# A change to a kernel

A Trainium2 kernel in raw Bass. Each change is traced through the code before it is run; then its result is given, and at the end why.

## The inputs

From the reference program:

~~~python
D_MODEL = 1024
BATCH = 1
SEQ = 256
DEPTH = 1
MEM_LEN = 256
HEAD_DIM = 128
ATTN_HEADS = 6
ATTN_KV_HEADS = 2
ATTN_GROUP = ATTN_HEADS // ATTN_KV_HEADS
WINDOW = 128
BLOCK = 128
ROPE_DIM = HEAD_DIM // 4
ROPE_THETA = 500000.0
LRU_WIDTH = 768
LRU_BLOCKS = 6
LRU_BLOCK_W = LRU_WIDTH // LRU_BLOCKS
CONV_WIDTH = 4
CONV_LEFT = CONV_WIDTH // 2
LRU_C = 8.0
MEM_HEADS = 4
N_BRANCH = 3
PEER_HEADS = 8
PEER_KEYS = 128
PEER_EXPERTS = PEER_KEYS * PEER_KEYS
PEER_QDIM = 256
PEER_HALF = PEER_QDIM // 2
PEER_TOPK = 16
PEER_CHUNK = 128
EPS = 1e-6
NEG_INF = -1e30
ATTN_Q_W = ATTN_HEADS * HEAD_DIM
ATTN_KV_W = ATTN_KV_HEADS * HEAD_DIM
MEM_Q_W = MEM_HEADS * HEAD_DIM
GATE_W = N_BRANCH * D_MODEL
IN_W = ATTN_Q_W + 2 * ATTN_KV_W + 2 * LRU_WIDTH + MEM_Q_W + GATE_W
DEPTH_2 = 2
CHUNK = 64
HEAD_DIM_2 = 64
N_MIX_HEADS = D_MODEL // HEAD_DIM_2
SELF_HEADS = N_MIX_HEADS - MEM_HEADS
SWA_KV_HEADS = 3
SWA_GROUP = SELF_HEADS // SWA_KV_HEADS
WINDOW_CHUNKS = WINDOW // CHUNK
def setup_inputs(seed=0):
    out = dict(first_inputs(seed))
    for name, value in second_inputs(seed + 1).items():
        if name != "x":
            out[name + "_2"] = value
    return out
def setup_inputs(seed=0):
    import zlib
    import numpy as np
    out = dict(_drawn_inputs(seed))
    spreads = {}
    factors = {'g_mix': 2.704,
     'g_mem': 7.698,
     'gate_b': 7.988,
     'attn_sink': 64.0,
     'lru_br': 22.965,
     'lru_bi': 16.587,
     'attn_sinks_2': 8.0,
     'b_router_2': 6.066,
     'g_ffn': 8.0}
    for name, (base, spread) in spreads.items():
        noise = np.random.default_rng([zlib.crc32(name.encode()), seed]).standard_normal(out[name].shape)
        drawn = base * np.exp(spread * noise) if base else spread * noise
        out[name] = __import__('jax').numpy.asarray(drawn.astype(out[name].dtype))
    for name, factor in factors.items():
        out[name] = (out[name] * factor).astype(out[name].dtype)
    return out
~~~

## The kernel

This version passes the check below. Parts that the changes do not touch are left out, as marked.

~~~python
import math
from contextlib import ExitStack
import numpy as np
import concourse.bass as bass
from concourse import mybir
F32, I32, U32, R32 = mybir.dt.float32, mybir.dt.int32, mybir.dt.uint32, mybir.dt.float32r
ALU, ACT, AX = mybir.AluOpType, mybir.ActivationFunctionType, mybir.AxisListType
P = 128
S, D = 256, 1024
TILES, KD = S // P, D // P
HALVES = D // 512
EPS, LN_EPS = 1e-6, 1e-5
NEG = -1e30
THETA = 500000.0
AH, AKV, HD = 6, 2, 128
GROUP = AH // AKV
LW, LB = 768, 6
CONV = 4
MH = 4
PH, PK, TOPK = 8, 128, 16
PICKS = PH * TOPK
SH, SKV, MH2, HD2 = 12, 3, 4, 64
# ... lines 23 to 28 left out
N_IN = 50
LAG = 3
RING, UNIT = 6, KD * 512
BANKS = 8
UV = 8
# ... lines 34 to 41 left out
CONST = {}
# ... lines 43 to 48 left out
def constants():
    c = np.zeros((P, N_CONST), np.float32)
    def put(name, value):
        at, n = CONST[name]
# ... lines 53 to 69 left out
    put("rot2", rotation(HD2, HD2 // 4))
    put("iota", np.broadcast_to(np.arange(P), (P, P)))
    put("freq1", freqs(HD, HD // 4))
    put("freq2", freqs(HD2, HD2 // 4))
# ... lines 74 to 79 left out
class Plan:
    def __init__(self):
        self.products, self.nth, self.bank, self.freed = [], {}, {}, {}
        self.count = {"vector": 0, "scalar": 0}
        self.units, self.unit = [], {}
        self.loaded = [0] * RING
        self.at = 0
    def product(self, name, by):
        self.bank[name] = len(self.products) % BANKS
        self.products.append(name)
# ... lines 90 to 97 stand in the diff
        self.unit[name] = (slot, self.loaded[slot])
        self.at += 1
def make_plan():
    pl = Plan()
    pr = pl.product
    heads = []
    def transposed(tag):
        for k in range(KD):
            pr((tag, k), "scalar")
    def attention(kinds):
# ... lines 108 to 110 left out
        for i in range(n + LAG):
            if i < n:
                pr(("S", base + i), "vector")
            if 2 <= i < n + 2:
                pr(("T", base + i - 2), "scalar")
            if i >= LAG:
                pr(("V", base + i - LAG), "vector")
# ... lines 118 to 121 left out
    for t in range(TILES):
        pr(("vm", t), "scalar")
    transposed("hT")
    for c in range(C_V):
        pr(("in", c), "scalar")
        if c >= 1:
            pr(("rope", c - 1), "vector")
    for t in range(TILES):
        pr(("v", t), "scalar")
        if t == 0:
            pr(("rope", C_V - 1), "vector")
    for c in range(C_XL, N_IN):
        pr(("in", c), "scalar")
    pl.att1 = attention([("self1", h) for h in range(AH)] + [("mem1", h) for h in range(MH)])
    for d in range(2):
        for b in range(LB):
            pr(("lru", d, b), "scalar")
    for br in range(3):
        for c in range(KD):
            pr(("merge", br, c), "vector")
    for t in range(TILES):
# ... lines 143 to 156 stand in the diff
    transposed("x2T")
    pl.att2 = []
    for layer in range(2):
        if layer:
            memory2(layer)
        nk = SKV if layer == 0 else SH // 2
        for c in range(SH // 2 + nk):
            pr(("in2", layer, c), "scalar")
            if c >= 1:
                if layer == 0:
                    pr(("rope2", c - 1), "vector")
        if layer == 0:
            pr(("rope2", SH // 2 + nk - 1), "vector")
        for t in range(TILES):
            for h in range(1 + layer):
                pr(("v2", layer, t, h), "scalar")
        for c in range(2):
            pr(("qm2", layer, c), "scalar")
        if layer == 1:
            pr(("forget",), "vector")
        kind = ("swa", "fox")[layer]
        pl.att2.append(attention([(kind, h) for h in range(SH)] + [("mem2", h) for h in range(MH2)]))
# ... lines 179 to 193 left out
    pl.heads = heads
    return pl
def two_blocks(nc, a):
    pl = make_plan()
    ctx = ExitStack()
    sem = lambda name: ctx.enter_context(nc.semaphore(name))
    placed = ExitStack()
    taken = []
    def sb(name, n, dt=F32):
        taken.append(n)
        return placed.enter_context(nc.sbuf_tensor(name, [P, n], dt))
    def cols_of(w, c0, n):
        return w.rearrange("(k p) n -> p k n", p=P)[:, :, c0:c0 + n]
    def rows_of(w, k0, nk):
        return w.rearrange("(k p) n -> p k n", p=P)[:, k0:k0 + nk, :]
    for u in range(2):
        pl.add_unit(("mem_kv", u), [(0, KD, 512, cols_of(a["w_mem_kv"][0], 512 * u, 512))],
                    [("km", MH - 1), ("vm", TILES - 1)][u])
    for u in range(13):
        n = min(512, N_IN * P - 512 * u)
        last = ("in", min(4 * u + 3, N_IN - 1)) if u != 2 else ("in", 11)
        pl.add_unit(("w_in", u), [(0, KD, n, cols_of(a["w_in"][0], 512 * u, n))], last)
    pl.add_unit("lru_w", [(0, 12, P, a["lru_wr"][0].rearrange("d h c e -> c (d h) e")),
                          (12 * P, 12, P, a["lru_wi"][0].rearrange("d h c e -> c (d h) e"))], ("lru", 1, LB - 1))
    for br, (name, nk) in enumerate((("p_attn", AH), ("p_lru", LB), ("p_mem", MH))):
        for u in range(2):
# ... lines 220 to 228 stand in the diff
        w = a["w_swa"] if layer == 0 else a["w_in_fox_2"][0]
        width = w.shape[1] // P * P
        for u in range(-(-width // 512)):
            n = min(512, width - 512 * u)
            if layer == 0:
                last = (("in2", 0, 3), ("in2", 0, 7), ("v2", 0, 1, 0), ("qm2", 0, 1))[u]
            else:
                last = (("in2", 1, 3), ("in2", 1, 7), ("in2", 1, 11), ("v2", 1, 1, 0), ("qm2", 1, 1))[u]
            pl.add_unit(("w_in2", layer, u), [(0, KD, n, cols_of(w, 512 * u, n))], last)
        for u in range(HALVES):
            pl.add_unit(("w_out2", layer, u), [(0, KD, 512, cols_of(a["w_out_2"][layer], 512 * u, 512))],
# ... lines 240 to 242 left out
    pl.at += -pl.at % RING
# ... lines 244 to 246 left out
    assert N_EU % RING == 0
    e_loaded, per_expert = [], [0] * RING
# ... lines 249 to 279 left out
    slot = lambda s: ring[:, s * UNIT:(s + 1) * UNIT]
    const = sb("constants", N_CONST)
    cols = sb("columns", N_COLS)
    C = lambda name: const[:, CONST[name][0]:sum(CONST[name])]
    col = lambda name, i=0, n=1: cols[:, COLS[name][0] + i:COLS[name][0] + i + n]
    ident = C("ident")
    tok = lambda ap: ap.rearrange("p (t n) -> p t n", t=TILES)
    x_tok = tok(sb("x_tok", TILES * D)[:, :])
    actT_flat = sb("actT", KD * S)
    actT = actT_flat[:, :].rearrange("p (k s) -> p k s", k=KD)
# ... lines 290 to 322 left out
    pq = area(2 * PH * S, S)
    sc = area(TILES * 2 * PH * PK).rearrange("p (t c k) -> p t c k", t=TILES, k=PK)
    diag = area(TOPK * P, P)
    idx_u, idx_v, gate_st, u_dot, u_act, pick_w = (area(TILES * TOPK, TOPK, dt) for dt in (I32, I32, None, None, None, None))
    find, find_less = area(2 * PK, PK), area(2 * PK, PK)
    top_v, top_u, top_f = area(2 * TOPK, TOPK), area(2 * TOPK, TOPK, U32), area(2 * TOPK, TOPK)
    cand, cand_less = area(TOPK * TOPK), area(TOPK * TOPK)
    best, best_u, best_z, best_e = area(TOPK), area(TOPK, None, U32), area(TOPK), area(TOPK)
# ... lines 331 to 338 stand in the diff
    attention_scratch()
    mem2T = region[:, REGION - KD * S:REGION].rearrange("p (k s) -> p k s", k=KD)
    q2, qm2 = area(SH // 2 * S, S), area(2 * S, S)
    kz = area(SH * S, S)
    assert top[0] <= 7 * S + 4 * PH * S
    v2 = area(TILES * SH * HD2, SH * HD2)
# ... lines 345 to 347 left out
    kmz, vm2 = area(MH2 * S, S), area(TILES * MH2 * HD2, MH2 * HD2)
    ffT = region[:, 0:FC * S].rearrange("p (f s) -> p f s", f=FC)
    silu_ff = region[:, FC * S:(FC + 2) * S].rearrange("p (b s) -> p b s", b=2)
    assert (FC + 2) * S <= top[0] <= REGION - KD * S
    N_HI = HIS * UNIT // 2
# ... lines 353 to 357 left out
    ye = area(D)
# ... lines 359 to 364 left out
    ones, before = area(P), area(P)
# ... lines 366 to 382 left out
    psum = ctx.enter_context(nc.psum_tensor("psum", [P, BANKS, 512], F32))
    weight_in = [sem(f"weight_in{s}") for s in range(RING)]
    product_ready = sem("product_ready")
    freed = {"vector": sem("freed_by_vector"), "scalar": sem("freed_by_scalar")}
    x_in, const_in, mem_in, pos_in, mem2_in = (sem(n) for n in ("x_in", "const_in", "mem_in", "pos_in", "mem2_in"))
# ... lines 388 to 399 left out
    u_in, v_in = [sem(f"u_in{k}") for k in range(UV)], [sem(f"v_in{k}") for k in range(UV)]
    dots_done, gelu_done, weights_done, diag_done = (sem(n) for n in ("dots_done", "gelu_done", "pick_weights_done", "diag_done"))
    v_used = sem("v_used")
    zeros_ready, forget_exp, forget_e, cum_ready = (sem(n) for n in ("zeros_ready", "forget_exp", "forget_e", "cum_ready"))
# ... lines 404 to 411 left out
    for layer in range(2):
# ... lines 413 to 416 left out
    def wait_product(eng, name):
        eng.wait_ge(product_ready, pl.nth[name])
        return psum[:, pl.bank[name], :]
    def wait_freed(eng, name):
        by, n = pl.freed[name]
        eng.wait_ge(freed[by], n)
    def wait_row(eng, i):
        eng.wait_ge(row_in[i % 2], 16 * (i // 2 + 1))
        return rows[:, i % 2, :]
    class Own:
        def __init__(self, eng, s):
            self.eng, self.s, self.n = eng, s, 0
        def __call__(self, ins):
            self.n += 1
            ins.then_inc(self.s, 1)
# ... lines 432 to 444 stand in the diff
        E_BANK["ge", n] = 4 + n % 2
    for n in range(N_SUM):
        E_BANK["sum", n] = n
    for h in range(HALVES):
        E_BANK["gather", h], E_BANK["y", h] = 4 + h, 6 + h
    e_by = lambda j: "vector" if j[0] in ("up", "ge", "gather", "sum") else "scalar"
    e_at = lambda j, over: E_ORDER[over].index(j)
    e_read = {over: {by: [j for j in E_ORDER[over] if j in E_BANK and e_by(j) == by] for by in ("vector", "scalar")} for over in (False, True)}
    e_nth = lambda j, over: e_read[over][e_by(j)].index(j) + 1
    e_n = {by: len(js) for by, js in e_read[False].items()}
    def e_before(j, over):
        same = [i for i in E_ORDER[over] if E_BANK.get(i) == E_BANK[j]]
        at = same.index(j)
        return (same[at - 1], False) if at else (same[-1], True)
    def halves(i, words):
# ... lines 460 to 463 left out
        return words[:, 0:n * D].rearrange("p (k n) -> p k n", n=D)[:, :, 512 * h:512 * h + 512]
    piece = lambda i: halves(i, slot(i // 2 % RING))
    low_of = lambda i: halves(i, slots_low[i // 2 % RING])
# ... lines 467 to 471 left out
    def wait_split(eng, s, what, b, over):
        eng.wait_ge(s, b * N_SPLIT + N_SPLIT + E_SPLITS[over].index(what) + 1)
    def turn_before(what, b, over):
        return b - 1 if what in FIRST + GATHERED and not over else b
    def each_expert(eng, body, skip):
        with eng.Fori(0, NE - 1) as e:
            body(e, e, False)
        body(NE - 1, NE - 1, False)
        eng.wait_ge(routed, 1)
        with eng.Fori(0, NE) as e:
            n = eng.value_load(count_i[0:1, bass.ds(e, 1)], min_val=0, max_val=S)
            with eng.If(n > P):
                body(e, e + NE, True)
            with eng.Else():
                skip(e + NE)
# ... lines 487 to 493 stand in the diff
        sp.dma_start(cols[:, :], a["columns"]).then_inc(const_in, 16)
        sp.dma_start(x_tok[:, :, :], a["x"][0].rearrange("(t p) n -> p t n", p=P)).then_inc(x_in, 16)
        for n, (name, s, loads, _, before) in enumerate(pl.units):
            if n in peer_slots:
                sp.wait_ge(*((dots_done, DOTS0 + STEPS * TOPK) if s in U_SLOTS else (v_used, USED0 + STEPS * TOPK)))
            elif before is not None:
                if before[0] == "ff_out_used":
                    sp.wait_ge(ff_out_used, before[1] + 1)
                else:
                    sp.wait_ge(product_ready, pl.nth[before])
            for at, nk, n, src in loads:
                sp.dma_start(slot(s)[:, at:at + nk * n].rearrange("p (k n) -> p k n", k=nk), src).then_inc(weight_in[s], 16)
        sp.wait_ge(product_ready, pl.nth["out2", 1, TILES - 1, HALVES - 1])
        def expert_loads(e, b, over):
            one = slice(e, e + 1) if isinstance(e, int) else bass.ds(e, 1)
            for j in range(N_EU):
                s = j % RING
                if j >= RING:
                    sp.wait_ge(e_product, b * N_EP + N_EP + last_use(j - RING, over) + 1)
                elif over:
                    sp.wait_ge(e_product, b * N_EP + N_EP)
                else:
                    sp.wait_ge(e_product, b * N_EP + last_use(j - RING + N_EU, over) + 1)
                if j < FC // 2:
                    w = a["w_exp_in_2"][0][one, :, :].rearrange("e (k p) n -> p (e k) n", p=P)
                    for half in range(2):
                        sp.dma_start(slot(s)[:, half * 8 * S:(half + 1) * 8 * S].rearrange("p (k n) -> p k n", k=KD),
                                     w[:, :, half * FF + S * j:half * FF + S * (j + 1)]).then_inc(weight_in[s], 16)
# ... lines 522 to 528 left out
        def skip(b):
            for s in range(RING):
                sp.wait_ge(weight_in[s], b * per_expert[s] + pl.loaded[s])
                sp.sem_inc(weight_in[s], per_expert[s])
# ... lines 533 to 537 left out
    def _(pool):
        own = Own(pool, pool_step)
        pool.dma_start(pos_i, a["positions"][0].partition_broadcast(P)).then_inc(pos_in, 16)
        def load_row(i):
# ... lines 542 to 544 left out
            src = a[name[0]][name[1]] if isinstance(name, tuple) else (a[name] if name == "g_final" else a[name][0])
            pool.dma_start(rows[:, i % 2, :], src.partition_broadcast(P)).then_inc(row_in[i % 2], 16)
        for i in range(4):
            load_row(i)
# ... lines 549 to 555 stand in the diff
            pool.wait_ge(dots_done, s * TOPK + k + 1)
            pool.sem_inc(gathers, 1)
            pool.indirect_dma_start(u_ring[:, k % UV, :], None, a["peer_u"][0],
                                    bass.IndirectOffsetOnAxis(idx_u[:, t, k:k + 1], 0)).then_inc(u_in[k % UV], 16)
        def gather_v(s, t, k):
            if k == 0:
                pool.wait_ge(v_index, s + 1)
            pool.wait_ge(v_used, USED0 + s * TOPK + k - UV + 1)
            pool.sem_inc(gathers, 1)
            pool.indirect_dma_start(v_ring[:, k % UV, :], None, a["peer_v"][0],
# ... lines 566 to 577 stand in the diff
    def _(act):
        own = Own(act, scalar_step)
        def give(ins, name):
            ins.then_inc(freed["scalar"], 1)
            assert pl.freed[name] == ("scalar", give.n + 1), name
            give.n += 1
        give.n = 0
        def copy_out(name, dst, func=ACT.Copy, n=None, **kw):
            src = wait_product(act, name)
            n = n or dst.free_size()
            src = src[:, 0:n]
            if len(dst.shape) == 3:
                src = src.rearrange("p (a b) -> p a b", b=dst.shape[2])
            give(act.activation(dst, src, func, **kw), name)
# ... lines 592 to 648 left out
        for c in range(C_G, N_IN):
            copy_out(("in", c), gates[:, c - C_G, :], ACT.Sigmoid, bias=col("gate_b", c - C_G))
# ... lines 651 to 654 left out
        for d in range(2):
            if d:
                act.wait_ge(lru_done, 1)
            for b in range(LB):
                bank = wait_product(act, ("lru", d, b))
                act.activation(lru_ri[:, b, 0, :], bank[:, 0:S], ACT.Sigmoid, bias=col("lru_br", d * LB + b))
                give(act.activation(lru_ri[:, b, 1, :], bank[:, S:2 * S], ACT.Sigmoid, bias=col("lru_bi", d * LB + b)),
                     ("lru", d, b))
            act.wait_ge(freed["scalar"], pl.freed[("lru", d, LB - 1)][1])
            for b in range(LB):
                own(act.activation(lru_a[:, b, :], lru_ri[:, b, 0, :], ACT.Exp, scale=sp_e[:, d * LB + b:d * LB + b + 1]))
                act.activation(lru_ri[:, b, 0, :], lru_ri[:, b, 0, :], ACT.Tanh,
                               scale=sp_p[:, d * LB + b:d * LB + b + 1]).then_inc(lru_at, 1)
            for b in range(LB):
                act.wait_ge(lru_sq_in, d * LB + b + 1)
# ... lines 670 to 707 stand in the diff
                if c < SH // 2:
                    copy_out(name, q2[:, c, :])
                elif layer == 0:
                    if c >= SH // 2 + 2:
                        act.wait_ge(rope_ready, C_V + c - 1)
                    copy_out(name, k_raw[:, c % 2, :])
# ... lines 714 to 720 stand in the diff
                if layer == 0:
                    copy_out(("v2", 0, t, 0), v2[:, t, 0:2 * SKV * HD2])
                else:
                    copy_out(("v2", 1, t, 0), v2[:, t, 0:512])
                    copy_out(("v2", 1, t, 1), v2[:, t, 512:SH * HD2])
            for c in range(2):
                copy_out(("qm2", layer, c), qm2[:, c, :])
# ... lines 728 to 748 left out
        def split(what, b, over):
# ... lines 750 to 754 left out
            else:
                src, dst = piece(n), hi_of(n)
                if n % 2 == 0:
                    u = n // 2
                    turn = b if over or n >= HIS else b + 1
                    act.wait_ge(weight_in[u % RING], turn * per_expert[u % RING] + pl.loaded[u % RING] + e_loaded[u])
                if n >= HIS or not over:
                    act.wait_ge(e_product, b * N_EP + N_EP + e_at(piece_end((n - HIS) % N_PIECE), over) + 1)
            act.activation(dst, src, ACT.Copy).then_inc(e_hi, 1)
        def turned_selection(b, over):
            bank = wait_e(("pickT", 0), b, over)[:, 0:TILES * P]
            act.activation(pickT[:, :, :], bank.rearrange("p (t s) -> p t s", t=TILES), ACT.Copy).then_inc(e_freed["scalar"], 1)
        def expert(e, b, over):
# ... lines 768 to 782 left out
            y_out = lambda h: act.activation(ye[:, 512 * h:512 * h + 512], wait_e(("y", h), b, over), ACT.Copy).then_inc(e_freed["scalar"], 1)
# ... lines 784 to 792 left out
            if isinstance(b, int):
                act.wait_ge(e_hi, b * N_SPLIT + N_SPLIT + E_SPLITS[over].index(FIRST[0]))
                act.sem_inc(e_hi, HIS)
# ... lines 796 to 798 left out
        def skip(b):
            act.wait_ge(e_freed["scalar"], b * e_n["scalar"] + e_n["scalar"])
            act.sem_inc(e_freed["scalar"], e_n["scalar"])
            act.wait_ge(e_silu, b * (FC // 2))
            act.sem_inc(e_silu, FC // 2)
            act.wait_ge(e_hi, b * N_SPLIT + N_SPLIT)
            act.sem_inc(e_hi, N_SPLIT)
        act.sem_inc(e_freed["scalar"], HALVES)
        act.sem_inc(e_hi, N_SPLIT - HIS - HALVES)
# ... lines 808 to 813 left out
    def _(pe):
        def begin(name):
            i = pl.nth[name] - 1
            if i >= BANKS:
                wait_freed(pe, pl.products[i - BANKS])
            return psum[:, pl.bank[name], :]
        def end(ins, name):
            assert pl.nth[name] == end.n + 1, name
            end.n += 1
            ins.then_inc(product_ready, 1)
        end.n = 0
        def unit(name, nk, n, at=0):
            s, count = pl.unit[name]
            pe.wait_ge(weight_in[s], count)
            return slot(s)[:, at:at + nk * n].rearrange("p (k n) -> p k n", k=nk)
        def transposes(tag, src, nth):
            pe.wait_ge(normed, 2 * nth)
# ... lines 831 to 835 left out
        def feature_major(name, w, c, src, nk):
            bank = begin(name)
            for k in range(nk):
                ins = pe.matmul(bank[:, 0:S], w[:, k, c * P:(c + 1) * P], src[:, k, :], start=(k == 0), stop=(k == nk - 1))
            end(ins, name)
# ... lines 841 to 845 left out
        def turn(name, rot, src, after):
            wait_freed(pe, after)
# ... lines 848 to 897 left out
        for c in range(C_XL, N_IN):
            feature_major(("in", c), unit(("w_in", c // 4), KD, 512 if c < 48 else 256), c % 4, actT, KD)
# ... lines 900 to 903 left out
        wr, wi = unit("lru_w", 12, P), unit("lru_w", 12, P, 12 * P)
# ... lines 905 to 911 left out
        for br, (name, nk, src) in enumerate((("p_attn", AH, qa), ("p_lru", LB, gl), ("p_mem", MH, qm))):
            if br == 1:
                pe.wait_ge(lru_done, 2)
            for c in range(KD):
                feature_major(("merge", br, c), unit((name, c // 4), nk, 512), c % 4, src, nk)
        pe.wait_ge(merged, KD)
        for t in range(TILES):
            for h in range(HALVES):
# ... lines 920 to 931 stand in the diff
                                    start=True, stop=True)
                end(ins, ("sc", t, g))
        def memory2(layer):
            w = unit(("mem_kv2", layer), KD, 512)
            for c in range(2):
# ... lines 937 to 957 stand in the diff
        transposes("x2T", x_tok, 4)
        wait_freed(pe, ("x2T", KD - 1))
        for layer in range(2):
            if layer:
                memory2(layer)
# ... lines 963 to 966 left out
            for c in range(SH // 2 + nk):
                feature_major(("in2", layer, c), unit(("w_in2", layer, c // 4), KD, 512), c % 4, actT, KD)
                if c >= 1 and layer == 0:
                    turn(("rope2", c - 1), "rot2", raw(c - 1), ("in2", 0, c - 1))
            if layer == 0:
                turn(("rope2", SH // 2 + nk - 1), "rot2", raw(SH // 2 + nk - 1), ("in2", 0, SH // 2 + nk - 1))
                for t in range(TILES):
                    token_major(("v2", 0, t, 0), unit(("w_in2", 0, 2), KD, 512), t, P, 3 * P, actT)
                for c in range(2):
                    feature_major(("qm2", 0, c), unit(("w_in2", 0, 3), KD, 256), c, actT, KD)
# ... lines 977 to 1030 left out
        pe.sem_inc(e_product, e_at(GATHERED[0], False))
# ... lines 1032 to 1035 left out
        bank = begin(("place",))
# ... lines 1037 to 1042 left out
        wait_freed(pe, ("place",))
# ... lines 1044 to 1054 left out
        def gather_tokens(b, over):
            pe.wait_ge(picked, b + 2)
            for j in GATHERED:
                bank = psum[:, E_BANK[j], :] if isinstance(b, int) and b < 0 else bank_of(j, b, over)
                for k in range(4):
                    at = (4 * j[1] + k) * P
# ... lines 1061 to 1070 left out
        def expert(e, b, over):
# ... lines 1072 to 1075 left out
            for j in Y:
# ... lines 1077 to 1086 left out
                if i < 2 * N_UP:
                    n, half = divmod(i, 2)
# ... lines 1089 to 1118 left out
        def skip(b):
            pe.wait_ge(e_product, b * N_EP + N_EP)
            pe.sem_inc(e_product, N_EP)
        gather_tokens(-1, False)
        pe.wait_ge(e_product, e_at(GATHERED[-1], False) + 1)
        pe.sem_inc(e_product, N_SUM)
# ... lines 1125 to 1127 left out
    def _(dve):
        own = Own(dve, vector_step)
        def give(ins, name, wait=False):
            ins.then_inc(freed["vector"], 1)
            assert pl.freed[name] == ("vector", give.n + 1), name
            give.n += 1
            if wait:
                dve.wait_ge(freed["vector"], give.n)
        give.n = 0
        n_square, n_normed, n_row, n_angle, n_rope = [0], [0], [0], [0], [0]
        def tell(ins, s, count, wait=False):
# ... lines 1139 to 1142 left out
        def rms_norm(src, dst):
# ... lines 1144 to 1153 left out
            dve.sem_inc(row_used, 1)
        rms_junk = work[:, 0, :]
        def layer_norm():
# ... lines 1157 to 1161 left out
            dve.sem_inc(square_ready, 1)
# ... lines 1163 to 1173 left out
            dve.sem_inc(row_used, 2)
# ... lines 1175 to 1191 left out
        def rope(name, raw, after, outs=None):
# ... lines 1193 to 1195 left out
            wait_freed(dve, after)
# ... lines 1197 to 1205 left out
        def attention(base, n, out):
            for i in range(n + LAG):
                if i < n:
# ... lines 1209 to 1213 left out
                    scale = HD ** -0.5 if kind in ("self1", "mem1") else SCALE2
# ... lines 1215 to 1250 left out
        dve.sem_inc(row_used, 1)
        rope_tables(0)
        dve.wait_ge(x_in, 16)
        dve.wait_ge(product_ready, pl.nth[("memT", KD - 1)])
# ... lines 1255 to 1257 left out
        dve.wait_ge(product_ready, pl.nth[("hT", KD - 1)])
# ... lines 1259 to 1283 left out
        for d in range(2):
# ... lines 1285 to 1302 left out
            dve.sem_inc(lru_done, 1)
        for br in range(3):
            for c in range(KD):
                bank = wait_product(dve, ("merge", br, c))[:, 0:S]
                if br == 0:
                    give(dve.tensor_tensor(gates[:, c, :], gates[:, c, :], bank, ALU.mult), ("merge", br, c), True)
                else:
                    gg = gates[:, br * KD + c, :]
                    give(dve.tensor_tensor(gg, gg, bank, ALU.mult), ("merge", br, c), True)
                    ins = dve.tensor_tensor(gates[:, c, :], gates[:, c, :], gg, ALU.add)
# ... lines 1313 to 1315 left out
                        ins.then_inc(merged, 1)
        for t in range(TILES):
            for h in range(HALVES):
                bank = wait_product(dve, ("out1", t, h))
# ... lines 1320 to 1329 stand in the diff
                n[0] += 1
                ins.then_inc(search_step, 1)
                if wait:
                    wait_steps()
            def wait_steps():
                dve.wait_ge(search_step, s * N_SEARCH + n[0])
            def wait_turn():
                n[0] += 1
                dve.sem_inc(search_step, 1)
            head = bass.ds((s - t), 2) if not isinstance(s, int) else slice(s - t, s - t + 2)
            step(dve.tensor_copy(find, sc[:, t, head, :]))
            wait_turn()
            step(dve.max(top_v[:, 0, 0:8], find[:, 0, :]), False)
            step(dve.max(top_v[:, 1, 0:8], find[:, 1, :]))
            wait_turn()
            for x in range(2):
                step(dve.match_replace(find_less[:, x, :], top_v[:, x, 0:8], find[:, x, :], -3.0e38), False)
                step(dve.max_index(top_u[:, x, 0:8], top_v[:, x, 0:8], find[:, x, :]), x == 1)
            wait_turn()
            step(dve.max(top_v[:, 0, 8:16], find_less[:, 0, :]), False)
# ... lines 1350 to 1363 left out
            dve.sem_inc(best_ready, 1)
# ... lines 1365 to 1374 left out
            dve.sem_inc(search_done, 1)
            dve.wait_ge(best_exp, s + 1)
            step(dve.reciprocal(den[:, 0:1], esum[:, 0:1]))
            step(dve.tensor_scalar(gate_st[:, t, :], best_e, den[:, 0:1], None, ALU.mult))
            assert n[0] == N_SEARCH
        N_SEARCH = 34
        def peer_step(dots, total, search):
            if total is not None:
                s, t = total
                dve.wait_ge(v_used, USED0 + (s - 1) * TOPK)
                dve.tensor_copy(idx_v[:, t, :], idx_u[:, t, :]).then_inc(v_index, 1)
                dve.wait_ge(gelu_done, s + 1)
                dve.tensor_tensor(pick_w[:, t, :], u_act[:, t, :], gate_st[:, t, :], ALU.mult).then_inc(weights_done, 1)
                dve.wait_ge(v_index, s + 1)
                dve.wait_ge(weights_done, s + 1)
            if search is not None:
                search_for(*search)
            if dots is not None:
                s, t = dots
                for k in range(TOPK):
# ... lines 1395 to 1417 stand in the diff
        dve.wait_ge(root_ready, n_square[0])
        own(dve.reciprocal(rstd, rstd))
        row = wait_row(dve, n_row[0])
        n_row[0] += 1
        for t in range(TILES):
            tell(dve.scalar_tensor_tensor(x_tok[:, t, :], x_tok[:, t, :], rstd[:, t:t + 1], row, ALU.mult, ALU.mult), normed, n_normed, True)
        dve.sem_inc(row_used, 1)
        for layer in range(2):
# ... lines 1426 to 1432 stand in the diff
                        rope(("rope2", c), q2[:, c, :], ("in2", 0, c))
                    else:
                        j = 2 * (c - SH // 2)
                        rope(("rope2", c), k_raw[:, c % 2, :], ("in2", 0, c), (kz[:, j, :], kz[:, j + 1, :]))
            else:
# ... lines 1438 to 1440 left out
                give(dve.tensor_scalar(z, bank[0:SH, 0:S], col("b_forget")[0:SH], None, ALU.add), ("forget",), True)
# ... lines 1442 to 1449 left out
            def out(kind, h):
                c = h // 2 if kind != "mem2" else SH // 2 + h // 2
                return h % 2 * HD2, h % 2 * HD2 + HD2, actT[:, c, :]
            attention(pl.att2[layer], SH + MH2, out)
            for t in range(TILES):
                for h in range(HALVES):
                    bank = wait_product(dve, ("out2", layer, t, h))
                    xx = x_tok[:, t, 512 * h:512 * h + 512]
                    give(dve.scalar_tensor_tensor(xx, xx, ALPHA, bank, ALU.mult, ALU.add), ("out2", layer, t, h), True)
            layer_norm()
            if layer == 0:
                for f in range(FC):
# ... lines 1462 to 1464 left out
                    dve.sem_inc(ff_ready, 1)
                for t in range(TILES):
                    for h in range(HALVES):
                        bank = wait_product(dve, ("down", t, h))
                        xx = x_tok[:, t, 512 * h:512 * h + 512]
# ... lines 1470 to 1480 left out
        dve.sem_inc(router_exp, 1)
# ... lines 1482 to 1491 left out
        dve.sem_inc(router_e, 1)
        bank = wait_product(dve, ("place",))
# ... lines 1494 to 1498 left out
        give(dve.tensor_copy(count_i, bank[:, 2 * NE:3 * NE]), ("place",), True)
        dve.sem_inc(e_freed["vector"], e_n["vector"] - HALVES - N_SUM)
        dve.sem_inc(e_low, N_SPLIT - HIS - HALVES)
        dve.sem_inc(routed, 1)
# ... lines 1503 to 1505 left out
        def select(e, b, over):
# ... lines 1507 to 1513 left out
            else:
                dve.sem_inc(pick_step, 1)
# ... lines 1516 to 1522 left out
        def split(what, b, over):
# ... lines 1524 to 1533 left out
            dve.wait_ge(e_low, b * N_SPLIT + N_SPLIT + E_SPLITS[over].index(what) + 1)
            dve.sem_inc(e_freed["vector"], 1)
        def expert(e, b, over):
# ... lines 1537 to 1550 left out
            if not over:
                if isinstance(b, int):
                    dve.wait_ge(e_low, b * N_SPLIT + N_SPLIT + E_SPLITS[over].index(FIRST[0]))
                    dve.sem_inc(e_low, HIS)
# ... lines 1555 to 1561 left out
        def skip(b):
            dve.sem_inc(pick_step, 3)
            dve.wait_ge(picked, b + 1)
            dve.sem_inc(picked, 1)
            dve.wait_ge(e_low, b * N_SPLIT + N_SPLIT)
            dve.sem_inc(e_low, N_SPLIT)
            dve.wait_ge(e_freed["vector"], b * e_n["vector"] + e_n["vector"])
            dve.sem_inc(e_freed["vector"], e_n["vector"])
# ... lines 1570 to 1572 left out
        dve.sem_inc(e_freed["vector"], N_SUM)
# ... lines 1574 to 1627 left out
~~~

## The check

Each version is built for the chip and then run in the instruction-level simulator with its race detector on. The run must end, and the outputs must be finite and agree with the reference within bounds. A version can fail by a data race, a semaphore race, a deadlock, NaN or inf, wrong values, a read of memory that it has not written, or a refusal by the build. The simulator fills memory that was never written with NaN and refuses most reads of bytes that still belong to an earlier tile.

## Change 1, to the kernel above

~~~diff
--- before.py
+++ after.py
@@ -90,8 +90,8 @@
         self.nth[name] = len(self.products)
         self.count[by] += 1
         self.freed[name] = (by, self.count[by])
-    def add_unit(self, name, loads, last):
-        slot = self.at % RING
+    def add_unit(self, name, loads, last, slot=None):
+        slot = self.at % RING if slot is None else slot
         self.loaded[slot] += 16 * len(loads)
         before = [u for u in self.units if u[1] == slot]
         self.units.append((name, slot, loads, last, before[-1][3] if before else None))
@@ -143,14 +143,14 @@
         for h in range(HALVES):
             pr(("out1", t, h), "vector")
     transposed("h2T")
-    for c in range(2 * PH):
-        pr(("pq", c), "scalar")
-    for t in range(TILES):
-        for g in range(4):
+    for g in range(4):
+        for c in range(4 * g, 4 * g + 4):
+            pr(("pq", c), "scalar")
+        for t in range(TILES):
             pr(("sc", t, g), "scalar")
     def memory2(layer):
         for c in range(2):
-            pr(("km2", layer, c), "vector")
+            pr(("km2", layer, c), "scalar")
         for t in range(TILES):
             pr(("vm2", layer, t), "scalar")
     memory2(0)
@@ -220,9 +220,15 @@
             pl.add_unit((name, u), [(0, nk, 512, cols_of(a[name][0], 512 * u, 512))], ("merge", br, 4 * u + 3))
     for u in range(HALVES):
         pl.add_unit(("w_out", u), [(0, KD, 512, cols_of(a["w_out"][0], 512 * u, 512))], ("out1", TILES - 1, u))
-    for u in range(4):
-        pl.add_unit(("peer_q", u), [(0, KD, 512, cols_of(a["w_peer_q"][0], 512 * u, 512))], ("pq", 4 * u + 3))
     pl.add_unit("sub_keys", [(0, 2 * PH, PK, a["sub_keys_T"])], ("sc", TILES - 1, 3))
+    peer_q = lambda u: (("peer_q", u), [(0, KD, 512, cols_of(a["w_peer_q"][0], 512 * u, 512))], ("pq", 4 * u + 3))
+    for u in range(3):
+        pl.add_unit(*peer_q(u))
+    place = lambda name: pl.unit[name][0]
+    U_SLOTS = (place(("w_out", 0)), place(("w_out", 1)))
+    V_SLOTS = (place(("peer_q", 1)), place(("peer_q", 2)))
+    pl.add_unit(*peer_q(3), slot=place(("peer_q", 0)))
+    pl.at += (place("sub_keys") - pl.at) % RING
     for layer in range(2):
         pl.add_unit(("mem_kv2", layer), [(0, KD, 512, cols_of(a["w_mem_kv_2"][layer], 0, 512))],
                     ("vm2", layer, TILES - 1))
@@ -331,8 +337,7 @@
     place_u, place_f, key_f, idx_f = area(2 * TOPK, TOPK, U32), area(2 * TOPK, TOPK), area(2 * TOPK, TOPK), area(TOPK)
     hot = area(2 * TOPK * TOPK).rearrange("p (x k c) -> p x k c", x=2, c=TOPK)
     peer_top = top[0]
-    U_SLOTS, V_SLOTS = (0, 1), (2, 3)
-    assert UV * D == 2 * UNIT
+    assert UV * D == 2 * UNIT and U_SLOTS[1] == U_SLOTS[0] + 1 and V_SLOTS[1] == V_SLOTS[0] + 1
     rows_of_slots = lambda ss: ring[:, ss[0] * UNIT:(ss[1] + 1) * UNIT].rearrange("p (r n) -> p r n", n=D)
     u_ring, v_ring = rows_of_slots(U_SLOTS), rows_of_slots(V_SLOTS)
     top[0] = 0
@@ -432,13 +437,18 @@
             self.eng.wait_ge(self.s, self.n)
     STEPS = PH * TILES
     DOTS0, USED0 = UV, TOPK + 1
-    def peer_steps(eng, step):
+    def peer_steps(eng, step, apart):
         step((0, 0), None, (1, 1))
-        with eng.Fori(0, PH - 1) as h:
+        step((1, 1), (0, 0), (2, 0))
+        step((2, 0), (1, 1), (3, 1))
+        apart()
+        with eng.Fori(1, PH - 1) as h:
             step((h * TILES + 1, 1), (h * TILES, 0), (h * TILES + 2, 0))
             step((h * TILES + 2, 0), (h * TILES + 1, 1), (h * TILES + 3, 1))
         step((STEPS - 1, 1), (STEPS - 2, 0), None)
         step(None, (STEPS - 1, 1), None)
+    at_step = lambda now, s: now is not None and isinstance(now[0], int) and now[0] == s
+    peer_bank = lambda t, half: (pl.nth["vm2", 0, TILES - 1] + HALVES * t + half) % BANKS
     E_BANK = {("pickT", 0): 6}
     for n in range(N_UP):
         E_BANK["up", n] = n % 4
@@ -487,7 +497,7 @@
     block = ctx.enter_context(nc.Block())
     @block.sync
     def _(sp):
-        after = [u[0] for u in pl.units].index("sub_keys") + 1
+        after = [u[0] for u in pl.units].index(("peer_q", 3)) + 1
         peer_slots = [next(n for n in range(after, len(pl.units)) if pl.units[n][1] == s) for s in U_SLOTS + V_SLOTS]
         sp.dma_start(work[:, :, :], a["mem"][0].rearrange("(t p) n -> p t n", p=P)).then_inc(mem_in, 16)
         sp.dma_start(const[:, :], a["constants"]).then_inc(const_in, 16)
@@ -549,7 +559,6 @@
         pool.wait_ge(product_ready, pl.nth[("out1", TILES - 1, HALVES - 1)])
         pool.dma_start(mem2T[:, :, :], a["mem_2_T"].rearrange("(k p) s -> p k s", p=P)).then_inc(mem2_in, 16)
         pool.dma_start(pos_i, a["positions_2"][0].partition_broadcast(P)).then_inc(pos_in, 16)
-        pool.wait_ge(product_ready, pl.nth[("pq", 2 * PH - 1)])
         def gather_u(s, t, k):
             if k == 0:
                 pool.wait_ge(search_done, s + 1)
@@ -566,12 +575,14 @@
                                     bass.IndirectOffsetOnAxis(idx_v[:, t, k:k + 1], 0)).then_inc(v_in[k % UV], 16)
         AHEAD = 4
         def gathers_of_step(dots, total, search):
+            if at_step(total, 0):
+                pool.wait_ge(product_ready, pl.nth["pq", 11])
             for k in range(-AHEAD, TOPK):
                 if dots is not None and k + AHEAD < TOPK:
                     gather_u(*dots, k + AHEAD)
                 if total is not None and k >= 0:
                     gather_v(*total, k)
-        peer_steps(pool, gathers_of_step)
+        peer_steps(pool, gathers_of_step, lambda: None)
         for i in range(4, len(rows_order)):
             load_row(i)
     @block.scalar
@@ -670,38 +681,63 @@
                 act.activation(lru_ri[:, b, 0, :], lru_ri[:, b, 0, :], ACT.Sqrt).then_inc(lru_sq_out, 1)
         root()
         transposed("h2T")
-        for c in range(2 * PH):
-            copy_out(("pq", c), pq[:, c, :])
-        for t in range(TILES):
-            for g in range(4):
+        def queries(c0, c1):
+            for c in range(c0, c1):
+                copy_out(("pq", c), pq[:, c, :])
+        def scores(g):
+            for t in range(TILES):
                 copy_out(("sc", t, g), sc[:, t, 4 * g:4 * g + 4, :])
-        for t in range(TILES):
-            copy_out(("vm2", 0, t), vm2[:, t, :])
+        def memory2(layer):
+            for c in range(2):
+                bank = wait_product(act, ("km2", layer, c))
+                act.activation(kmz[0:HD2, 2 * c, :], bank[0:HD2, 0:S], ACT.Copy)
+                give(act.activation(kmz[HD2:P, 2 * c + 1, :], bank[HD2:P, 0:S], ACT.Copy), ("km2", layer, c))
+            for t in range(TILES):
+                copy_out(("vm2", layer, t), vm2[:, t, :])
         def best_exps(s):
             act.wait_ge(best_ready, s + 1)
             act.activation(best_e, best_z, ACT.Exp, accum_out=esum[:, 0:1]).then_inc(best_exp, 1)
+        def diagonals(s, t):
+            act.wait_ge(weights_done, s + 1)
+            for k in range(TOPK):
+                act.wait_ge(v_used, USED0 + (s - 1) * TOPK + k + 1)
+                act.activation(diag[:, k, :], ident, ACT.Copy, scale=pick_w[:, t, k:k + 1]).then_inc(diag_done, 1)
+        def gelu(s, t):
+            act.wait_ge(dots_done, DOTS0 + s * TOPK + TOPK)
+            act.activation(u_act[:, t, :], u_dot[:, t, :], ACT.Gelu_apprx_tanh).then_inc(gelu_done, 1)
         def peer_step(dots, total, search):
+            if at_step(dots, 0):
+                queries(0, 4)
+                scores(0)
+                queries(4, 5)
+                best_exps(0)
+                queries(5, 7)
+                best_exps(1)
+                queries(7, 8)
+                scores(1)
+                queries(8, 12)
+                scores(2)
+                queries(12, 14)
+                gelu(0, 0)
+                return
             if total is not None:
-                s, t = total
-                act.wait_ge(weights_done, s + 1)
-                for k in range(TOPK):
-                    act.wait_ge(v_used, USED0 + (s - 1) * TOPK + k + 1)
-                    act.activation(diag[:, k, :], ident, ACT.Copy, scale=pick_w[:, t, k:k + 1]).then_inc(diag_done, 1)
+                diagonals(*total)
+            if at_step(dots, 1):
+                queries(14, 16)
             if search is not None:
                 best_exps(search[0])
+            if at_step(dots, 1):
+                scores(3)
             if dots is not None:
-                s, t = dots
-                act.wait_ge(dots_done, DOTS0 + s * TOPK + TOPK)
-                act.activation(u_act[:, t, :], u_dot[:, t, :], ACT.Gelu_apprx_tanh).then_inc(gelu_done, 1)
-        best_exps(0)
-        peer_steps(act, peer_step)
+                gelu(*dots)
+        act.wait_ge(zeros_ready, 1)
+        peer_steps(act, peer_step, lambda: memory2(0))
         rope_tables(1)
         root()
         transposed("x2T")
         for layer in range(2):
             if layer:
-                for t in range(TILES):
-                    copy_out(("vm2", layer, t), vm2[:, t, :])
+                memory2(layer)
             nk = SKV if layer == 0 else SH // 2
             for c in range(SH // 2 + nk):
                 name = ("in2", layer, c)
@@ -714,7 +750,7 @@
                 else:
                     bank = wait_product(act, name)
                     j = 2 * (c - SH // 2)
-                    act.wait_ge(zeros_ready, 2)
+                    act.wait_ge(zeros_ready, 3)
                     act.activation(kz[0:HD2, j, :], bank[0:HD2, 0:S], ACT.Copy)
                     give(act.activation(kz[HD2:P, j + 1, :], bank[HD2:P, 0:S], ACT.Copy), name)
             for t in range(TILES):
@@ -920,12 +956,13 @@
                 token_major(("out1", t, h), unit(("w_out", h), KD, 512), t, 0, 512, gates)
         transposes("h2T", work, 3)
         wait_freed(pe, ("h2T", KD - 1))
-        for c in range(2 * PH):
-            feature_major(("pq", c), unit(("peer_q", c // 4), KD, 512), c % 4, actT, KD)
-        wait_freed(pe, ("pq", 2 * PH - 1))
+        pe.sem_inc(v_used, USED0)
         keys = unit("sub_keys", 2 * PH, PK)
-        for t in range(TILES):
-            for g in range(4):
+        for g in range(4):
+            for c in range(4 * g, 4 * g + 4):
+                feature_major(("pq", c), unit(("peer_q", g), KD, 512), c % 4, actT, KD)
+            wait_freed(pe, ("pq", 4 * g + 3))
+            for t in range(TILES):
                 bank = begin(("sc", t, g))
                 for c in range(4):
                     ins = pe.matmul(bank[:, c * PK:(c + 1) * PK], pq[:, 4 * g + c, t * P:(t + 1) * P], keys[:, 4 * g + c, :],
@@ -937,21 +974,19 @@
                 feature_major(("km2", layer, c), w, c, mem2T, KD)
             for t in range(TILES):
                 token_major(("vm2", layer, t), w, t, 256, 256, mem2T)
-        pe.wait_ge(mem2_in, 16)
-        memory2(0)
-        wait_freed(pe, ("km2", 0, 1))
-        wait_freed(pe, ("vm2", 0, TILES - 1))
-        pe.sem_inc(v_used, USED0)
+        wait_freed(pe, ("sc", TILES - 1, 3))
         def weighted_sum(s, t, first):
             for k in range(TOPK):
                 pe.wait_ge(diag_done, s * TOPK + k + 1)
                 pe.wait_ge(v_in[k % UV], s * 32 + 16 * (k // UV + 1))
                 for half in range(HALVES):
-                    ins = pe.matmul(psum[:, 2 * t + half, :], diag[:, k, :], v_ring[:, k % UV, 512 * half:512 * half + 512],
+                    ins = pe.matmul(psum[:, peer_bank(t, half), :], diag[:, k, :], v_ring[:, k % UV, 512 * half:512 * half + 512],
                                     start=(first and k == 0), stop=(k == TOPK - 1), skip_group_check=True)
                 ins.then_inc(v_used, 1)
         for t in range(TILES):
             weighted_sum(t, t, True)
+        pe.wait_ge(mem2_in, 16)
+        memory2(0)
         with pe.Fori(1, PH) as h:
             for t in range(TILES):
                 weighted_sum(h * TILES + t, t, False)
@@ -1320,10 +1355,9 @@
                 xx = x_tok[:, t, 512 * h:512 * h + 512]
                 give(dve.tensor_tensor(xx, xx, bank, ALU.add), ("out1", t, h), True)
         rms_norm(x_tok, work)
-        for t in range(TILES):
-            for g in range(4):
-                wait_freed(dve, ("sc", t, g))
         dve.sem_inc(dots_done, DOTS0)
+        dve.memset(kmz, 0.0).then_inc(zeros_ready, 1)
+        dve.wait_ge(zeros_ready, 1)
         def search_for(s, t):
             n = [0]
             def step(ins, wait=True):
@@ -1395,23 +1429,19 @@
                     dve.wait_ge(u_in[k % UV], s * 32 + 16 * (k // UV + 1))
                     dve.tensor_tensor_reduce(u_ring[:, k % UV, :], u_ring[:, k % UV, :], work[:, t, :], 1.0, 0.0, ALU.mult, ALU.add,
                                              u_dot[:, t, k:k + 1]).then_inc(dots_done, 1)
+        def all_scores():
+            wait_freed(dve, ("sc", TILES - 1, 3))
+        wait_freed(dve, ("sc", TILES - 1, 0))
         search_for(0, 0)
-        own(dve.memset(kmz, 0.0))
-        def memory_keys(layer):
-            for c in range(2):
-                bank = wait_product(dve, ("km2", layer, c))
-                own(dve.tensor_copy(kmz[0:HD2, 2 * c, :], bank[0:HD2, 0:S]))
-                give(dve.tensor_copy(kmz[HD2:P, 2 * c + 1, :], bank[HD2:P, 0:S]), ("km2", layer, c))
-        memory_keys(0)
-        peer_steps(dve, peer_step)
+        peer_steps(dve, peer_step, all_scores)
         dve.memset(kz, 0.0).then_inc(zeros_ready, 1)
-        dve.wait_ge(zeros_ready, 1)
+        dve.wait_ge(zeros_ready, 2)
         rope_tables(1)
         dve.wait_ge(v_used, USED0 + STEPS * TOPK)
         for t in range(TILES):
             for half in range(HALVES):
                 xx = x_tok[:, t, 512 * half:512 * half + 512]
-                own(dve.tensor_tensor(xx, xx, psum[:, 2 * t + half, :], ALU.add))
+                own(dve.tensor_tensor(xx, xx, psum[:, peer_bank(t, half), :], ALU.add))
         for t in range(TILES):
             own(dve.tensor_tensor_reduce(work[:, t, :], x_tok[:, t, :], x_tok[:, t, :], 1.0, 0.0, ALU.mult, ALU.add, stat[:, t:t + 1]))
         tell(dve.tensor_scalar(stat, stat, 1.0 / D, EPS, ALU.mult, ALU.add), square_ready, n_square)
@@ -1426,7 +1456,6 @@
             if layer == 1:
                 own(dve.memset(kz, 0.0))
                 dve.sem_inc(zeros_ready, 1)
-                memory_keys(layer)
             if layer == 0:
                 for c in range(SH // 2 + SKV):
                     if c < SH // 2:
~~~

### Trace

**Step 1. Inventory.**
- `add_unit`: optional `slot`.
- `make_plan`: `pq`/`sc` interleaved per group `g`; `km2` becomes a scalar product.
- Units: `sub_keys` before `peer_q`; `peer_q` 3 forced into `peer_q` 0's slot; `U_SLOTS`/`V_SLOTS` computed; `pl.at` advanced.
- Slot constants removed, adjacency asserted.
- `peer_steps`: steps 1 and 2 peeled, `apart()` hook, `Fori(1, PH - 1)`; `at_step`, `peer_bank` added.
- SP: `after` index moved.
- Pool: wait on `pq` 15 removed, wait on `pq` 11 added before the first V gather.
- ACT: `queries`, `scores`, `memory2`, `diagonals`, `gelu` interleaved; `zeros_ready` target 2 becomes 3.
- PE: `v_used` raised earlier; `memory2(0)` moved after two weighted sums; two `wait_freed` removed; banks by `peer_bank`.
- DVE: `kmz` memset moved forward, `memory_keys` removed, waits on `sc` narrowed.

**Step 2. Ring slots.** Units in order: `mem_kv` 0-1, `w_in` 2-14, `lru_w` 15, three merge pairs 16-21, `w_out` 22-23 in slots 4 and 5, `sub_keys` 24 in slot 0, `peer_q` 0-2 in slots 1, 2, 3. `peer_q` 3 is forced to slot 1, whose previous unit is `peer_q` 0 with last product `pq` 3, so its load waits for that. `pl.at` is then 29 and `(0 - 29) % 6` = 1, giving 30, slot 0. U is (4, 5), V is (2, 3); both are adjacent.
`mem_kv2` 0 takes slot 0 and waits for `sc` (1, 3). `w_in2` 0 units take slots 1-4 and the first `w_out2` takes 5, so `peer_slots` finds the first refill of 2, 3, 4 and 5. SP reaches `mem_kv2` 0 before the blocking `v_used` wait on slot 2. `loaded` stays cumulative per slot, so the PE waits hold. Lines 240 to 246 are left out, but `pl.at += -pl.at % RING` realigns the ring.

**Step 3. Do the gathers overwrite live weights?** U slots hold `w_out`, last read by `out1`; Pool has waited for `("out1", TILES - 1, HALVES - 1)`. V slots hold `peer_q` 1 and 2, last read by `pq` 7 and `pq` 11. The first V gather comes in step 1, after `pool.wait_ge(product_ready, pl.nth["pq", 11])`. Matmuls finish in program order by the Trainium skill's TensorE page, so that count covers both units.

**Step 4. ACT order against the plan.** Plan: `pq` 0-3, `sc` (0,0), (1,0), `pq` 4-7, two `sc`, `pq` 8-11, two `sc`, `pq` 12-15, two `sc`, `km2` 0-1, `vm2` 0-1. ACT step 0 does 0-4, scores 0, 4, 5-6, 7, scores 1, 8-11, scores 2, 12-13; step 1 does 14-15, scores 3; `apart` does `km2`, `vm2`. The `give` assertion therefore holds. DVE gives no `km2` now, and its vector counts shrink alike.

**Step 5. Can ACT, DVE, PE and Pool wait in a ring?** ACT's `best_exps(0)` needs search 0, which needs only `sc` (1, 0), already given. `best_exps(1)` needs search 1. `gelu(0, 0)` needs dots 0, whose first 8 U gathers need search 0 and the initial 8 in `dots_done`; the other 8 also wait for DVE's earlier dots of that step.
Step 1: `diagonals(0)` needs `weights_done` 1; DVE gives it after `gelu_done` 1, and its `v_used` waits run from 2 to 17, met by `USED0`. `pq` 14 is group position 20, and its bank waits for position 12, `pq` 8, already given. Then `best_exps(2)` needs search 2, which DVE runs before dots 1. `scores(3)` follows.
Pool may meanwhile sit at `gather_v` k = 8, needing `v_used` 18. That needs PE past `wait_freed(pe, ("sc", TILES - 1, 3))`, which `scores(3)` opens without Pool's help. PE's first `weighted_sum` then releases Pool, so dots 1 and `gelu(1)` proceed.
Step 2: `diagonals(1)` needs `v_used` 18 to 33, from sum 0. Sum 1 follows, then PE's `memory2(0)`, which ACT consumes in `apart`. Its weights need only `sc` (1, 3) as a product. No cycle remains.

**Step 6. Loop indices.** After peeling, h = 1 gives (3, 2, 4) and (4, 3, 5); h = 6 gives (13, 12, 14) and (14, 13, 15); the tail gives 15 and the final total. Every step occurs once. Searches 0-3 read `sc` columns 0-3, all group 0; search 4 reads columns 4 and 5 after `all_scores`. Inside `Fori` the index is no Python int, so `at_step` stays false; the tail's 15 is neither 0 nor 1.

**Step 7. PSUM banks.** Let N be `nth` of `vm2` (0, 1). Accumulators take N to N+3 modulo 8. `km2` and `vm2` occupy indices N-4 to N-1, the other four banks. The accumulators' previous users are N-8 to N-5: `pq` 14, `pq` 15, `sc` (0,3), `sc` (1,3), all freed by the wait before the sums. `km2` and `vm2` wait for their own predecessors through `begin`. The next `x2T` products fall on the accumulator banks, but `transposes` waits on `normed`, which DVE raises after adding the sums. Each accumulator bank gets one `first_mm` at k = 0, and no product shares it meanwhile.

**Step 8. Does PE read `kmz` or `vm2` too soon once the two waits are gone?** PE later executes `wait_freed(pe, ("x2T", KD - 1))`, a scalar count after `vm2` in ACT's order. `km2` is scalar now, so the same count covers it. For layer 1, ACT overwrites `kmz` only after `km2` (1, c), a product later than layer 0's PE reads. Lines 977 to 1030 are left out; a wait by name there would follow the changed owner.

**Step 9. `kmz` memset moved ahead of the queries.** Could it hit `pq`? `area` lines 290-322 and 345-347 are left out. `kmz` follows `q2`, `qm2`, `kz` and `v2`, 26 S of allocations. The assertion with `7 * S + 4 * PH * S` fits `pq` and `sc` ending at 39 S, which would put `pq` below 23 S. The saved `peer_top` points the same way, and `kmz` already had to survive the searches. Earlier users of the region feed `out1`, which DVE has awaited. ACT writes the halves after `act.wait_ge(zeros_ready, 1)`.

**Step 10. Counters and operands.** `zeros_ready` runs 1 for `kmz`, 2 for the first `kz`, 3 for layer 1; the shown waits are 1, 2 and 3. ACT reading PSUM partitions 64 to 127 into SBUF is legal, and GpSimd touches no PSUM. Raising `v_used` by 17 early exposes V gathers only, and step 3 covers them. The early `dots_done` increment exposes U gathers, which still need `search_done`.

**Step 11. Weighing.** No fault closes on the printed lines. The riskiest new access is the V gather into the `peer_q` 1 and 2 slots while queries still run, closed by the wait on `pq` 11; next is the early `kmz` memset, whose placement rests partly on unseen lines. The forecast is a pass.

Verdict before the run: it passes the check (chance of passing: 84 in 100).

### Result

The version passed the check.

## Why change 1 passed

A near version deadlocked:

~~~text
DeadlockException: Deadlock detected!
simulate(): machine quiescent with 7 timeline(s) still parked — deadlock:
  Core 0: DVE waits for PE, PE waits for ACT, ACT waits for DVE.
  The program has branches, so an instruction said to be still to come may never run.
  Core 0: DVE is stuck at I-9836 (TensorCopy, kernel.py:1419): v_used (Sem164) is 0 and must be >= 1. PE I-5143 (EventSemaphore, just before kernel.py:983) would add 17, but comes 9 instructions after I-5132, where PE is stuck; 64 more instructions would add to it.
[cut]
~~~

From that version to this one:

~~~diff
--- before.py
+++ after.py
@@ -957,4 +957,5 @@
         transposes("h2T", work, 3)
         wait_freed(pe, ("h2T", KD - 1))
+        pe.sem_inc(v_used, USED0)
         keys = unit("sub_keys", 2 * PH, PK)
         for g in range(4):
@@ -975,5 +976,4 @@
                 token_major(("vm2", layer, t), w, t, 256, 256, mem2T)
         wait_freed(pe, ("sc", TILES - 1, 3))
-        pe.sem_inc(v_used, USED0)
         def weighted_sum(s, t, first):
             for k in range(TOPK):
~~~

The easiest place to break was the first total. In step 1 DVE executes `dve.wait_ge(v_used, USED0 + (s - 1) * TOPK)` with s = 0, that is 17 - 16 = 1, before it raises `weights_done`. ACT's `diagonals(0, 0)` waits for `weights_done` 1, and only afterwards runs `queries(14, 16)` and `scores(3)`. PE can compute `pq` 14-15, whose banks ACT freed in step 0, but it cannot pass `wait_freed(pe, ("pq", 4 * g + 3))` for group 3 until ACT has copied them out.

Here `pe.sem_inc(v_used, USED0)` stands before the query products, so the value is already 17.

The near version put it after `wait_freed(pe, ("sc", TILES - 1, 3))`, which needs `scores(3)`. Its message shows the ring: DVE at I-9836 needs `v_used` 1 and sees 0; the 17 lies 9 instructions beyond I-5132, where PE is stuck; PE waits for ACT and ACT for DVE. PE's wait is likely the one for `pq` 15, and ACT's likely `weights_done`; the printed message names neither. The rule is from the code: the credit must be issued before PE first waits on ACT work that depends on it.

Before the change, ACT copied out all queries and scores before any peer step, so the later credit was harmless.

The trace in hindsight. The forecast was right. Step 5 decided it, but only in part: it lists ACT's `v_used` waits, 2 to 17, as "met by `USED0`", and does not trace DVE's wait for 1 or say that the credit precedes the queries. Step 10 is false in "exposes V gathers only": the early 17 also meets DVE's wait for 1 and ACT's waits for 2 to 17. The DVE wait is the one that deadlocked. Step 4 is wrong in "ACT step 0 does 0-4": `queries(0, 4)` stops at `pq` 3, and `pq` 4 comes only after `scores(0)`; its conclusion about the `give` assertion stands. The recounted slots, banks, bank positions and loop steps agree with the code. Steps 2, 8 and 9 leaned on left-out lines; the pass settles their doubts for the simulator run, not for the chip.

To carry over. When one engine's product work is interleaved with a credit-driven pipeline, list every wait on the initial credit on all engines, and check that the credit is issued before its producer first waits on work behind those waits.
